# A change to a kernel

A Trainium2 kernel in raw Bass. Each change is traced through the code before it is run; then its result is given, and at the end why.

## The inputs

From the reference program:

~~~python
D_MODEL = 2048
BATCH = 1
SEQ = 256
DEPTH = 1
DEC_BATCH = 8
DEC_SEQ = 1
PAST_LEN = 2048
PAGE_SIZE = 128
N_MEM = 256
CHUNK = 128
GMLP_GROUPS = 6
GMLP_GROUP_DIM = 128
GMLP_WIDTH = GMLP_GROUPS * GMLP_GROUP_DIM
POOL_WINDOWS = (2, 4, 8, 16)
POOL_GROUPS = len(POOL_WINDOWS)
POOL_GROUP_DIM = 192
POOL_WIDTH = POOL_GROUPS * POOL_GROUP_DIM
POOL_STATE = max(POOL_WINDOWS) - 1
XA_HEADS = 4
XA_HEAD_DIM = 128
XA_WIDTH = XA_HEADS * XA_HEAD_DIM
N_BRANCHES = 3
IN_WIDTH = 2 * GMLP_WIDTH + POOL_WIDTH + XA_WIDTH + N_BRANCHES * D_MODEL
SPLITS = (GMLP_WIDTH, 2 * GMLP_WIDTH, 2 * GMLP_WIDTH + POOL_WIDTH,
          2 * GMLP_WIDTH + POOL_WIDTH + XA_WIDTH)
N_EXPERT_GROUPS = 4
EXPERTS_PER_GROUP = 8
N_EXPERTS = N_EXPERT_GROUPS * EXPERTS_PER_GROUP
TOP_K = 2
D_EXPERT = 512
EPS = 1e-6
kernel_name = "hybrid_gmlp_pool_memxattn_hmoe_step"
_drawn_inputs = setup_inputs
def setup_inputs(seed: int = 0) -> dict:
    key = jax.random.key(seed)
    ks = iter(jax.random.split(key, 48))
    f32 = jnp.float32
    def nrm(shape, scale):
        return jax.random.normal(next(ks), shape, f32) * scale
    def gain(shape):
        return 1.0 + 0.05 * jax.random.normal(next(ks), shape, f32)
    G, E = N_EXPERT_GROUPS, EXPERTS_PER_GROUP
    return {
        "x_prompt": nrm((BATCH, SEQ, D_MODEL), 1.0),
        "x_sample": nrm((DEC_BATCH, DEC_SEQ, D_MODEL), 1.0),
        "mem_prompt": nrm((BATCH, N_MEM, D_MODEL), 1.0),
        "cache_mem_k": nrm((DEPTH, DEC_BATCH, N_MEM, XA_HEADS, XA_HEAD_DIM), 1.0),
        "cache_mem_v": nrm((DEPTH, DEC_BATCH, N_MEM, XA_HEADS, XA_HEAD_DIM), 1.0),
        "state_pool": nrm((DEPTH, DEC_BATCH, POOL_STATE, POOL_WIDTH), 1.0),
        "g_mix": gain((DEPTH, D_MODEL)),
        "w_in": nrm((DEPTH, D_MODEL, IN_WIDTH), D_MODEL ** -0.5),
        "ln_v_g": gain((DEPTH, GMLP_WIDTH)),
        "ln_v_b": nrm((DEPTH, GMLP_WIDTH), 0.02),
        "w_s": nrm((DEPTH, GMLP_GROUPS, CHUNK, CHUNK), CHUNK ** -0.5),
        "b_s": gain((DEPTH, GMLP_GROUPS, CHUNK)),
        "w_pool": nrm((DEPTH, POOL_GROUPS, POOL_GROUP_DIM, POOL_GROUP_DIM), POOL_GROUP_DIM ** -0.5),
        "pool_scale": gain((DEPTH, POOL_WIDTH)),
        "g_mem": gain((DEPTH, D_MODEL)),
        "w_mkv": nrm((DEPTH, D_MODEL, 2 * XA_WIDTH), D_MODEL ** -0.5),
        "w_br_a": nrm((DEPTH, GMLP_WIDTH, D_MODEL), GMLP_WIDTH ** -0.5),
        "w_br_b": nrm((DEPTH, POOL_WIDTH, D_MODEL), POOL_WIDTH ** -0.5),
        "w_br_c": nrm((DEPTH, XA_WIDTH, D_MODEL), XA_WIDTH ** -0.5),
        "w_o": nrm((DEPTH, D_MODEL, D_MODEL), D_MODEL ** -0.5),
        "g_ffn": gain((DEPTH, D_MODEL)),
        "w_rg": nrm((DEPTH, D_MODEL, G), D_MODEL ** -0.5),
        "b_rg": nrm((DEPTH, G), 0.01),
        "w_re": nrm((DEPTH, G, D_MODEL, E), D_MODEL ** -0.5),
        "b_re": nrm((DEPTH, G, E), 0.01),
        "w_gate": nrm((DEPTH, G, E, D_MODEL, D_EXPERT), D_MODEL ** -0.5),
        "w_up": nrm((DEPTH, G, E, D_MODEL, D_EXPERT), D_MODEL ** -0.5),
        "w_down": nrm((DEPTH, G, E, D_EXPERT, D_MODEL), D_EXPERT ** -0.5),
        "g_final": gain((D_MODEL,)),
    }
def setup_inputs(seed=0):
    import zlib
    import numpy as np
    out = dict(_drawn_inputs(seed))
    spreads = {}
    factors = {'ln_v_b': 2.935, 'b_re': 8.39}
    for name, (base, spread) in spreads.items():
        noise = np.random.default_rng([zlib.crc32(name.encode()), seed]).standard_normal(out[name].shape)
        drawn = base * np.exp(spread * noise) if base else spread * noise
        out[name] = __import__('jax').numpy.asarray(drawn.astype(out[name].dtype))
    for name, factor in factors.items():
        out[name] = (out[name] * factor).astype(out[name].dtype)
    return out
~~~

## The kernel

This version passes the check below. Parts that the changes do not touch are left out, as marked.

~~~python
import concourse.bass as bass
from concourse import mybir
from contextlib import ExitStack
F32 = mybir.dt.float32
F32R = mybir.dt.float32r
BF16 = mybir.dt.bfloat16
I32 = mybir.dt.int32
ALU = mybir.AluOpType
ACT = mybir.ActivationFunctionType
AX = mybir.AxisListType
P = 128
D = 2048
# ... lines 13 to 24 left out
NG, NE = 4, 8
NX = NG * NE
# ... lines 27 to 29 left out
CAP = 32
TINY = 2.0 ** -126
EPR = 4
ROUNDS = NX // EPR
CHUNK = 4096
# ... lines 35 to 39 left out
PIECES = 2
# ... lines 41 to 63 left out
def _span(count):
    global _n
    _n += count
    return _n - count
# ... lines 68 to 86 left out
A_E = _n
# ... lines 88 to 94 left out
ACC = ((0, P, 0, P), (0, P, P, P), (S0, S0 + TS, TP - S0, S0 + TS))
# ... lines 96 to 101 left out
POOL_AT = {kk: i for i, kk in enumerate((k, kb) for k, ks in enumerate(POOL_IN) for kb in ks)}
N_PB = len(POOL_AT)
def branch_kernel(nc, io, outs):
# ... lines 105 to 108 left out
    with ctx:
        def sb(name, n, dt=F32):
            return ctx.enter_context(nc.sbuf_tensor(name, [P, n], dt))
        def sem(name):
            return ctx.enter_context(nc.semaphore(name))
# ... lines 114 to 120 left out
        npass_i = sb("npass_i", 1, I32)
        bank = [ctx.enter_context(nc.psum_tensor(f"bank{i}", [P, 512], F32)) for i in range(8)]
# ... lines 123 to 230 left out
        def weights(c, jj, e, first):
            return words(c, jj * (CHUNK // 2) + e * DE, jj * (CHUNK // 2) + (e + 1) * DE, first)
# ... lines 233 to 237 left out
        beats = view(side, at, 192).rearrange("p (t i j) -> p t i j", t=3, i=NE)
        at += 192
        duel = view(side, at, 192).rearrange("p (t i j) -> p t i j", t=3, i=NE)
        at += 192
        tie = view(side, at, NE, NE)
        at += NE * NE
# ... lines 244 to 247 left out
        sel = sel4[:, 0:96].rearrange("p (t g e) -> p t g e", t=3, g=NG)
        self_ = sel4[:, 0:96].rearrange("p (t x) -> p t x", t=3)
        at += 3 * P // 2
        lg = view(side, at, 3, 36)
        at += 108
        t32 = side[:, at:at + 96].rearrange("p (t g e) -> p t g e", t=3, g=NG)
        at += 96
        r4 = [view(side, at + 12 * i, 3, NG) for i in range(3)]
        at += 36
        r8 = [view(side, at + 24 * i, 3, NE) for i in range(6)]
# ... lines 258 to 261 left out
        r1 = [view(ring, at + 3 * i, 3) for i in range(12)]
        at += 36
        thr = view(ring, at, 9)
        at += 9
        thr2 = view(ring, at, 9)
        at += 9
        npf = view(ring, at, 2)
# ... lines 269 to 271 left out
        combx = view(side, at, 3, NX + EPR)
        comb = combx[:, :, 0:NX].rearrange("p t (g e) -> p t g e", g=NG)
        at += 108
        pos = view(side, at, 3, NX + EPR)
        at += 108
        cidx = view(side, at, CAP)
        at += CAP
# ... lines 279 to 282 left out
        Pw = side[:, at:at + 384].rearrange("p (t e c) -> p t e c", t=3, e=EPR)
# ... lines 284 to 291 left out
        xgT = view(side, 0, KT, P)
        P01 = trunk[:, CHUNK + 3 * D + KT * P:].rearrange("p (t e c) -> p t e c", t=3, e=EPR)
# ... lines 294 to 299 left out
        gains, gmixc, gmemc, gffnr = view(small, 0, 60), view(small, 0, KT), view(small, 16, KT), view(small, 32, KT)
# ... lines 301 to 319 left out
        x_in, xt_in = [sem("x0_in"), sem("x1_in")], sem("xt_in")
        first_in = [sem(f"first{i}_in") for i in range(len(FIRST_PARTS))]
        first_hi, first_lo, first_used = sem("first_hi"), sem("first_lo"), sem("first_used")
        mrow_in, mem_hi_done, mem_ready, ones_ok = sem("mrow_in"), sem("mem_hi_done"), sem("mem_ready"), sem("ones_ok")
        dg0_ready, xn_done, xn_hi_done, xn_ready, kt_ready = (
            sem("dg0_ready"), sem("xn_done"), sem("xn_hi_done"), sem("xn_ready"), sem("kt_ready"))
        gcol_in, const_in, ln_in, pool_in = sem("gcol_in"), sem("const_in"), sem("ln_in"), sem("pool_w_in")
        state_in, router_in, gfin_in = sem("state_in"), sem("router_in"), sem("gfin_in")
        cache_in = [sem(f"cache{i}_in") for i in range(6)]
        kv_out, gv_out, st_out, y_out = sem("kv_out"), sem("gv_out"), sem("st_out"), sem("y_out")
        z_ready, z_done = sem("z_ready"), sem("z_done")
        aux_ready, aux_done = sem("aux_ready"), sem("aux_done")
        br_ready, merged = sem("br_ready"), sem("merged")
        id_ok, pool_chain, rc_ok = sem("id_ok"), sem("pool_chain"), sem("rc_ok")
        act_chain, dve_chain = sem("act_chain"), sem("dve_chain")
        mem_sqrt, x_sqrt, ln_var, ln_sqrt = sem("mem_sqrt"), sem("x_sqrt"), sem("ln_var"), sem("ln_sqrt")
        ss_zero = sem("ss_zero")
        ln_done, negm_ready, exp_done = sem("ln_done"), sem("negm_ready"), sem("exp_done")
        ck_used, cv_used = sem("ck_used"), sem("cv_used")
        diff_ready, pad_ok = sem("diff_ready"), sem("pad_ok")
        s_ready, dg_ready = sem("s_ready"), sem("dg_ready")
        merge_step = sem("merge_step")
        sq_blk, sq_added, h_sqrt, sq_ready, wr_ok, sq_zero, ss_ready = (
            sem("sq_blk"), sem("sq_added"), sem("h_sqrt"), sem("sq_ready"), sem("wr_ok"), sem("sq_zero"), sem("ss_ready"))
        turned, rows_in, pos_ready = sem("turned"), sem("rows_in"), sem("pos_ready")
# ... lines 345 to 351 stand in the diff
        hi_done, lo_done, br_split, br_hi_done = sem("hi_done"), sem("lo_done"), sem("br_split"), sem("br_hi_done")
        sp_step, xcol_in = sem("sp_step"), sem("xcol_in")
        lg_exp_in, lg_exp = sem("lg_exp_in"), sem("lg_exp")
        acc_ready, x_zero = sem("acc_ready"), sem("x_zero")
        tri_ok, sel_ready, np_ready = sem("tri_ok"), sem("sel_ready"), sem("np_ready")
        e_used, p_ready, p_step, silu_done, h_ready, y_ready = (
            sem("e_used"), sem("p_ready"), sem("p_step"), sem("silu_done"), sem("h_ready"), sem("y_ready"))
        sq_done, f_var, f_sqrt, f_rms = sem("sq_done"), sem("f_var"), sem("f_sqrt"), sem("f_rms")
        cidx_step, half_full, quarter_full, spread_ok = sem("cidx_step"), sem("half_full"), sem("quarter_full"), sem("spread_ok")
        tot_ready, half_used, late_half = sem("tot_ready"), sem("half_used"), sem("late_half")
        g_ready, g_taken, half0_full = sem("g_ready"), sem("g_taken"), sem("half0_full")
        first_turned, first_taken = sem("first_turned"), sem("first_taken")
        even_turned, even_taken = sem("even_turned"), sem("even_taken")
        y_final, ya_final, fin_ready, fin_sq = (
            sem("y_final"), sem("ya_final"), sem("fin_ready"), sem("fin_sq"))
        def raw_count(n, g=0):
            return g * 64 + 16 * ((N_MKV + n) // 2 + 1)
        def lo_after(n, g=0):
            return lo_done, g * (8 * PIECES) + PIECES * (N_MKV + n + 1)
        def pair_fills(q):
            return sum(16 for k in range(q + 1) if PAIR_SLOT[k] == PAIR_SLOT[q])
        def round_fills(q):
            return sum(16 for k in range(PAIRS) if PAIR_SLOT[k] == PAIR_SLOT[q])
        units_v = dense_units.rearrange("m p n -> p m n")
        chunk_v = expert_chunks.rearrange("r c p n -> p c r n")
        pair_v = expert_chunks.rearrange("r (q t) p n -> r q (t p n)", t=2).rearrange("r q (p m) -> p q r m", p=P)
        raw = [view(ring, b * KT * P, KT, P) for b in range(2)]
        def unit_load(sp, m, b):
            sp.dma_start(raw[b].rearrange("p j c -> p (j c)").unsqueeze(1), units_v[:, m, :]).then_inc(raw_full[b], 16)
        block = ctx.enter_context(nc.Block())
        @block.sync
        def _(sp):
# ... lines 384 to 387 left out
            for i, (q, n0, n1) in enumerate(FIRST_PARTS):
# ... lines 389 to 401 left out
            row = lambda a, n: a.rearrange("(o n) -> o n", o=1).to_broadcast([n, a.shape[0]])
# ... lines 403 to 407 left out
            for n in range(6 - N_MKV, N_Z + 2):
                next_unit(N_MKV + n)
                if n in (2, 3):
# ... lines 411 to 413 left out
                    if n == 3:
                        sp.dma_start(wsT, w_s_cols).then_inc(const_in, 16)
                        sp.dma_start(bs, b_s[0].rearrange("(o g) i -> o g i", o=1).to_broadcast([P, GG, P])).then_inc(const_in, 16)
# ... lines 417 to 449 left out
                if n == 15:
                    values_load(2)
                    values_load(3)
                    sp.wait_ge(aux_ready, A_SS + 1)
# ... lines 454 to 465 left out
            def words_of(c, n0, n1, round_of, signal, first=False):
                at = place(c)[1]
                src = chunk_v[:, c, round_of, n0:n1] if c // 2 == PAIRS - 1 else pair_v[:, c // 2, round_of, at + n0:at + n1]
                sp.dma_start(words(c, n0, n1, first).rearrange("p (o n) -> p o n", o=1), src).then_inc(signal, 16)
# ... lines 470 to 494 left out
            for n in range(N_OUT - 6, N_OUT + 16):
                next_unit(N_MKV + n)
                if n == N_OUT - 6:
                    sp.wait_ge(aux_done, A_PL + 6)
                    sp.dma_start(wr, router_cols).then_inc(router_in, 16)
                    sp.dma_start(lgb[:, 0:NG], row(b_rg[0], P)).then_inc(router_in, 16)
                    sp.dma_start(lgb[:, NG:36], row(b_re[0].rearrange("g e -> (g e)"), P)).then_inc(router_in, 16)
# ... lines 502 to 512 left out
            def half_load(c, half, signal):
                words_of(c, half * (CHUNK // 2), (half + 1) * (CHUNK // 2), slice(0, 1), signal, True)
            sp.wait_ge(joint_used, 1)
# ... lines 516 to 518 left out
            sp.wait_ge(joint_used, 2)
# ... lines 520 to 523 left out
            sp.wait_ge(joint_used, 3)
# ... lines 525 to 554 left out
            sp.wait_ge(np_ready, 1)
            npass = sp.value_load(npass_i[0:1, 0:1], min_val=1, max_val=9)
            with sp.Fori(0, npass) as k:
# ... lines 558 to 581 left out
                sp.nop()
# ... lines 583 to 593 left out
        def _(pool):
# ... lines 595 to 611 left out
            pool.wait_ge(aux_ready, A_SO + 1)
            nc.gpsimd.memset(hcol[:, :, T:SLOT], 0.0).then_inc(x_zero, 1)
            pool.wait_ge(x_zero, 1)
            pool.wait_ge(gfin_in, 16)
            nc.gpsimd.tensor_copy(hcol[:, :, TP + G0], g_cols).then_inc(extra_cols, 1)
            pool.wait_ge(router_in, 48)
            nc.gpsimd.memset(side[:, 0:4 * SLOT], 0.0).then_inc(sq_zero, 1)
            nc.gpsimd.tensor_tensor(wr, wr, gffnr.unsqueeze(2).to_broadcast([P, KT, 36]), ALU.mult).then_inc(wr_ok, 1)
            pool.wait_ge(br_ready, 2 * N_GRP)
            pool.wait_ge(merged, 2 + 2 * N_GRP)
            nc.gpsimd.memset(lgT, 0.0).then_inc(lt_ok, 1)
            nc.gpsimd.tensor_tensor(fold, ident[:, 0:LG], ident[:, 64:64 + LG], ALU.add).then_inc(lt_ok, 1)
            nc.gpsimd.memset(comb, 0.0).then_inc(tri_ok, 1)
            nc.gpsimd.memset(sel4, 0.0).then_inc(tri_ok, 1)
            nc.gpsimd.iota(cidx, pattern=[[1, CAP]], base=-FAR, channel_multiplier=0,
                           allow_small_or_imprecise_dtypes=True).then_inc(tri_ok, 1)
            nc.gpsimd.iota(thr, pattern=[[CAP, 9]], base=0, channel_multiplier=0,
                           allow_small_or_imprecise_dtypes=True).then_inc(tri_ok, 1)
            nc.gpsimd.memset(ones, 1.0).then_inc(pool_chain, 1)
            nc.gpsimd.memset(tie, TINY).then_inc(pool_chain, 1)
            pool.wait_ge(pool_chain, 3)
            nc.gpsimd.affine_select(out=tri, in_=ones, compare_op=ALU.is_gt, fill=0.0, base=0,
                                    pattern=[[1, P]], channel_multiplier=-1).then_inc(pool_chain, 1)
            pool.wait_ge(pool_chain, 4)
            nc.gpsimd.affine_select(out=tri, in_=tri, compare_op=ALU.not_equal, fill=-float(FAR), base=0,
                                    pattern=[[-1, P]], channel_multiplier=1).then_inc(tri_ok, 1)
            pool.nop().then_inc(y_ready, 1)
            nc.gpsimd.affine_select(out=tie, in_=tie,
# ... lines 640 to 647 stand in the diff
                ins.then_inc(pool_chain, 1)
                pool.wait_ge(pool_chain, steps[0])
            def over(a, n):
                return a.unsqueeze(2).to_broadcast([P, 3, n])
# ... lines 652 to 657 stand in the diff
            step(G.tensor_scalar(den, dm, 1.0, None, ALU.add))
            step(G.tensor_tensor(den, den, gsum, ALU.mult))
            pool.nop().then_inc(den_ready, 1)
# ... lines 661 to 667 stand in the diff
                step(G.tensor_tensor(comb[0:p1, t0:t1], hot, esel[0:p1, t0:t1].unsqueeze(2).to_broadcast([p1, n, NG, NE]), ALU.mult))
            pool.wait_ge(p_step, 3)
            G.tensor_tensor(Pw, P01, combx[:, :, 0:EPR].unsqueeze(3).to_broadcast([P, 3, EPR, CAP]), ALU.mult).then_inc(p_ready, 1)
            G.tensor_copy(combx[:, :, NX:NX + EPR], combx[:, :, 0:EPR]).then_inc(comb_ok, 1)
        @block.scalar
        def _(act):
            act.dma_start(gains, gain_cols[:, 0:60]).then_inc(gcol_in, 16)
            chain = [0]
            def link(ins):
                chain[0] += 1
                ins.then_inc(act_chain, 1)
                act.wait_ge(act_chain, chain[0])
            def take_z(n):
                act.wait_ge(z_ready, n + 1)
                return bank[n % 2]
            def hi_piece(b, p):
                js = slice(p * KT // PIECES, (p + 1) * KT // PIECES)
                nc.scalar.activation(w_hi[b][:, js, :], raw[b][:, js, :], ACT.Copy).then_inc(hi_done, 1)
            def split_hi(b, count, used):
                act.wait_ge(raw_full[b], count)
                act.wait_ge(*used)
                for p in range(PIECES):
                    hi_piece(b, p)
            def next_hi(n):
                split_hi(n % 2, raw_count(n + 2 - N_MKV), (z_ready, n + 1))
# ... lines 693 to 697 left out
            def first_high(b, q):
                js, signal = slice(4 * q, 4 * q + 4), (first_hi, 1) if q < 3 else (hi_done, PIECES)
                nc.scalar.activation(w_hi[b][:, js, :], first_raw[b][q], ACT.Copy).then_inc(*signal)
# ... lines 701 to 769 left out
            def probs_columns(hd):
                act.wait_ge(ht_ready, hd + 1)
                if hd >= 2:
                    act.wait_ge(aux_ready, A_HO[hd - 2] + 1)
# ... lines 774 to 848 left out
            for u in range(JOINT - 2):
                split_hi(u % 2, raw_count(N_OUT + K_JOINT + u + 2), (joint_used, u + 1))
# ... lines 851 to 862 left out
            act.wait_ge(lg_exp_in, 1)
            nc.scalar.activation(r4[0], r4[0], ACT.Exp).then_inc(lg_exp, 1)
            act.wait_ge(lg_exp_in, 2)
            nc.scalar.activation(r1[5], r1[5], ACT.Exp).then_inc(lg_exp, 1)
# ... lines 867 to 872 left out
            act.wait_ge(np_ready, 1)
            npass = act.value_load(npass_i[0:1, 0:1], min_val=1, max_val=9)
            with act.Fori(0, npass) as k:
                with act.Fori(0, ROUNDS) as r:
# ... lines 877 to 879 left out
                    for n in range(4):
# ... lines 881 to 886 left out
                        for t, (p0, p1, _, _) in enumerate(ACC):
# ... lines 888 to 890 left out
                            act.wait_ge(aux_done, it * JPR + (A_E + JOB_S[n] + t + 1))
# ... lines 892 to 895 left out
            for t, (p0, p1, _, _) in enumerate(ACC):
# ... lines 897 to 907 left out
        def _(dve):
            chain = [0]
            def link(ins):
                chain[0] += 1
                ins.then_inc(dve_chain, 1)
                dve.wait_ge(dve_chain, chain[0])
            def take(job):
                dve.wait_ge(aux_ready, job + 1)
# ... lines 916 to 925 left out
            def split_lo(n, g=0, pieces=range(PIECES)):
                for p in pieces:
                    js = slice(p * KT // PIECES, (p + 1) * KT // PIECES)
                    dve.wait_ge(hi_done, g * (8 * PIECES) + (PIECES * (N_MKV + n) + p + 1))
                    V.tensor_tensor(w_lo[n % 2][:, js, :], raw[n % 2][:, js, :], w_hi[n % 2][:, js, :],
                                    ALU.subtract).then_inc(lo_done, 1)
            def mem_low(q):
                for j in range(4 * q, 4 * q + 4):
                    dve.wait_ge(mem_hi_done, j + 1)
                    V.scalar_tensor_tensor(out=mem_lo[:, j, :], in0=first_mem[q][:, j % 4, :], scalar=gmemc[:, j:j + 1],
                                           in1=mem_hi[:, j, :], op0=ALU.mult, op1=ALU.subtract).then_inc(mem_ready, 1)
            def root_diag(root, i0, i1):
                link(V.reciprocal(r_all[:, i0:i1], r_all[:, i0:i1]))
# ... lines 939 to 941 left out
            def xn_scale(q):
                ps = take(A_R)
                for j in range(4 * q, 4 * q + 4):
                    ins = V.scalar_tensor_tensor(out=xT[:, j, :], in0=xT[:, j, :], scalar=gmixc[:, j:j + 1],
                                                 in1=ps[:, 0:T], op0=ALU.mult, op1=ALU.mult)
                    if j == KT - 1:
                        ins.then_inc(aux_done, 1)
                        dve.wait_ge(aux_done, A_R + 1)
                        ins = dve.nop()
                ins.then_inc(xn_done, 1)
            def xn_low(q):
                dve.wait_ge(xn_hi_done, q + 1)
                js = slice(4 * q, 4 * q + 4)
                V.tensor_tensor(xn_lo[:, js, :], xT[:, js, :], xn_hi[:, js, :], ALU.subtract).then_inc(xn_ready, 1)
            def first_low(b, q):
                dve.wait_ge(*((first_hi, 2 * q + b + 1) if q < 3 else (hi_done, PIECES * (b + 1))))
                js, signal = slice(4 * q, 4 * q + 4), (first_lo, 1) if q < 3 else (lo_done, PIECES)
                V.tensor_tensor(w_lo[b][:, js, :], first_raw[b][q], w_hi[b][:, js, :], ALU.subtract).then_inc(*signal)
# ... lines 960 to 986 left out
            V.tensor_tensor(dg[0:TS], ident[0:TS, 0:TS].unsqueeze(1).to_broadcast([TS, GG, TS]),
                            w00[0:TS, :].unsqueeze(2).to_broadcast([TS, GG, TS]), ALU.mult).then_inc(dg_ready, 1)
# ... lines 989 to 998 left out
            V.tensor_tensor(kT, kT, ps[:, 0:NM].unsqueeze(1).to_broadcast([P, NH, NM]), ALU.mult).then_inc(aux_done, 1)
            dve.wait_ge(aux_done, A_RM + 1)
            dve.nop().then_inc(kt_ready, 1)
            split_lo(10)
            for t, (_, n) in enumerate(TILES):
# ... lines 1004 to 1010 left out
            def ln_stats(t):
# ... lines 1012 to 1014 left out
                link(V.tensor_reduce(lmu[0:n, t:t + 1], v, AX.X, ALU.add))
                link(V.tensor_scalar(lmu[0:n, t:t + 1], lmu[0:n, t:t + 1], -1.0 / BW, None, ALU.mult))
                link(V.tensor_scalar(v, v, lmu[0:n, t:t + 1], None, ALU.add))
                link(V.tensor_tensor_reduce(out=ln_sq[0:n, :], in0=v, in1=v, scale=1.0, scalar=0.0,
                                            op0=ALU.mult, op1=ALU.add, accum_out=lvar[0:n, t:t + 1]))
            def ln_apply(t):
# ... lines 1021 to 1024 left out
                ins = V.tensor_tensor(v, v, lnb[0:n, :], ALU.add)
# ... lines 1026 to 1029 left out
            def head_max(hd):
                ps = take(A_SC[hd])
                link(V.tensor_reduce(mx[:, hd, :], ps[:, :].rearrange("p (t m) -> p t m", t=2), AX.X, ALU.max))
                V.tensor_scalar(negm[:, hd, :], mx[:, hd, :], -SCALE, None, ALU.mult).then_inc(negm_ready, 1)
            def head_norm(hd):
                dve.wait_ge(exp_done, hd + 1 + (hd > 1))
                link(V.reciprocal(rs[:, hd, :], rs[:, hd, :]))
# ... lines 1037 to 1041 left out
            def sample_max():
                ps = take(A_SS)
                link(V.tensor_reduce(smx, ps[:, 0:NM], AX.X, ALU.max))
                V.tensor_scalar(snegm, smx, -SCALE, None, ALU.mult).then_inc(negm_ready, 1)
            def sample_norm():
                dve.wait_ge(exp_done, 3)
                link(V.reciprocal(srs, srs))
# ... lines 1049 to 1067 left out
            V.tensor_scalar(lvar, lvar, 1.0 / BW, EPS, ALU.mult, ALU.add).then_inc(ln_var, 1)
# ... lines 1069 to 1079 left out
            link(V.reciprocal(lvar, lvar))
# ... lines 1081 to 1087 left out
            def pool_group(g, src, other):
                w = WINDOWS[g]
                if g:
                    b0 = (1, 3, 4)[g - 1]
                    lo = w - 1
                    link(V.tensor_tensor(other[:, b0:, lo:272], src[:, b0:, lo:272], src[:, b0:, lo - w // 2:272 - w // 2],
                                         ALU.add))
# ... lines 1095 to 1097 left out
                for k, p0, p1 in pieces:
                    V.scalar_tensor_tensor(out=diff[p0:p1, k, PAD:TP], in0=src[p0:p1, k, 2 * PAD:PAD + TP], scalar=1.0 / w,
                                           in1=pT[p0:p1, k, 2 * PAD:PAD + TP], op0=ALU.mult, op1=ALU.subtract)
                    link(V.tensor_tensor(tmp16[p0:p1, :], src[p0:p1, k, PAD:2 * PAD], rc[p0:p1, g, :], ALU.mult))
                    link(V.tensor_tensor(diff[p0:p1, k, 0:PAD], tmp16[p0:p1, :], pT[p0:p1, k, PAD:2 * PAD], ALU.subtract))
                    link(V.tensor_reduce(wsum[p0:p1, :], ext[p0:p1, k, :, PAD - w:PAD], AX.X, ALU.add))
                    link(V.scalar_tensor_tensor(out=diff[p0:p1, k, TP:T], in0=wsum[p0:p1, :], scalar=1.0 / w,
                                                in1=pT[p0:p1, k, PAD + TP:PAD + T], op0=ALU.mult, op1=ALU.subtract))
# ... lines 1106 to 1114 left out
            link(V.tensor_tensor(stA[:, :, 1:272], pT[:, :, 1:272], pT[:, :, 0:271], ALU.add))
            dve.wait_ge(rc_ok, 1)
            for g, w in enumerate(WINDOWS):
                link(V.tensor_scalar(rc[:, g, :], rc[:, g, :], float(w), None, ALU.min))
            link(V.reciprocal(rc, rc))
            dve.wait_ge(ext_ready, 1)
            head_out(3)
            for t in range(2):
                for i in range(2):
                    ps, g0, n = take(A_MX + 2 * t + i), 4 * i, 4 - 2 * i
                    V.tensor_tensor(brT[:, g0:g0 + n, t * P:(t + 1) * P], ps[:, 0:n * P].rearrange("p (g i) -> p g i", g=n),
                                    bs[:, g0:g0 + n, :], ALU.add).then_inc(aux_done, 1)
            ps = take(A_MX + 4)
            V.tensor_tensor(brT[:, 0:GG, TP:T], ps[:, 0:GG * TS].rearrange("p (g t) -> p g t", g=GG),
                            bs[:, :, 0:1].to_broadcast([P, GG, TS]), ALU.add).then_inc(aux_done, 1)
# ... lines 1130 to 1143 left out
            dve.nop().then_inc(diff_ready, 1)
# ... lines 1145 to 1149 left out
            def branch_low(i):
                j0, j1 = BR_PARTS[i]
                dve.wait_ge(br_hi_done, i + 1)
                V.tensor_tensor(br_lo[:, j0:j1, :], brT[:, j0:j1, :], br_hi[:, j0:j1, :], ALU.subtract).then_inc(br_split, 1)
            def merge(g, b):
# ... lines 1155 to 1162 left out
                V.tensor_tensor(gp[:, 3, :], gp[:, 0, :], gp[:, 1, :], ALU.add).then_inc(merge_step, 1)
                dve.wait_ge(merge_step, g * 12 + (6 * b + 4))
                V.tensor_tensor(gp[:, 0, :], gp[:, 3, :], gp[:, 2, :], ALU.add).then_inc(merge_step, 1)
# ... lines 1166 to 1169 left out
                V.tensor_tensor(mg_f[:, lo_cols], gp[:, 0, :], mg_f[:, hi_cols], ALU.subtract).then_inc(merged, 1)
# ... lines 1171 to 1183 left out
            def add_residual(k):
                ps = bank[k % 2] if k < K_JOINT + 2 else bank[2 + k % 2]
                dve.wait_ge(z_ready, Z_O + k + 1)
                V.tensor_tensor(hcol[:, k, 0:T], hcol[:, k, 0:T], ps[:, 0:T], ALU.add).then_inc(z_done, 1)
            def add_squares(k):
# ... lines 1189 to 1191 left out
                V.tensor_tensor(sq_sum[:, 0:T], sq_sum[:, 0:T], sq[:, k % 2, 0:T], ALU.add).then_inc(sq_added, 1)
# ... lines 1193 to 1201 left out
            for k in range(K_JOINT + 1, KT - 1):
                add_residual(k)
                add_squares(k - 1)
            add_squares(KT - 2)
            add_residual(KT - 1)
            dve.wait_ge(z_done, Z_O + KT)
            V.tensor_tensor(sq_last[:, 0:T], hcol[:, KT - 1, 0:T], hcol[:, KT - 1, 0:T], ALU.mult).then_inc(sq_ready, 1)
            dve.wait_ge(lg_ready, KT // 2)
            dve.wait_ge(lt_ok, 1)
            V.tensor_copy(lgT[0:LG, 0:T], bank[7][0:LG, 0:T]).then_inc(lgt_ready, 1)
            dve.wait_ge(router_in, 48)
            dve.wait_ge(tri_ok, 6)
            dve.wait_ge(h_sqrt, 1)
            link(V.reciprocal(rh, rh))
            dve.wait_ge(lgs_ready, 1)
            for t in range(3):
                ins = V.scalar_tensor_tensor(out=lg[:, t, :], in0=bank[5][:, t * LG:(t + 1) * LG], scalar=rh[:, t:t + 1], in1=lgb,
                                             op0=ALU.mult, op1=ALU.add)
            link(ins)
            def over(a, n):
                return a.unsqueeze(2).to_broadcast([P, 3, n])
            def ranks(vals, n, out):
                d, ahead = (v.rearrange("p t i j -> p t (i j)")[:, :, 0:n * n].rearrange("p t (i j) -> p t i j", j=n) for v in (beats, duel))
                link(V.tensor_tensor(d, vals.unsqueeze(2).to_broadcast([P, 3, n, n]), vals.unsqueeze(3).to_broadcast([P, 3, n, n]),
                                     ALU.subtract))
# ... lines 1227 to 1233 stand in the diff
            link(V.tensor_tensor(t32, lg[:, :, NG:36].rearrange("p t (g e) -> p t g e", g=NG),
                                 ohg.unsqueeze(3).to_broadcast([P, 3, NG, NE]), ALU.mult))
            esel, oh1, oh2, rank, e2, t8 = r8
            link(V.tensor_reduce(esel, t32.rearrange("p t g e -> p t e g"), AX.X, ALU.add))
            ranks(esel, NE, rank)
            link(V.tensor_scalar(t8, rank, 2.0, None, ALU.is_lt))
            for p1, t0, t1 in ((P, 0, 2), (TS, 2, 3)):
                n = t1 - t0
                hot = ohg[0:p1, t0:t1].unsqueeze(3).to_broadcast([p1, n, NG, NE])
                V.tensor_tensor(sel[0:p1, t0:t1], hot, t8[0:p1, t0:t1].unsqueeze(2).to_broadcast([p1, n, NG, NE]),
# ... lines 1244 to 1285 stand in the diff
                with dve.Fori(0, ROUNDS) as r:
                    it = k * ROUNDS + r
                    def add(n, job):
                        for t, (p0, p1, _, _) in enumerate(ACC):
                            dve.wait_ge(aux_ready, it * JPR + (A_E + job + t + 1))
# ... lines 1291 to 1296 stand in the diff
                        dve.wait_ge(aux_ready, it * JPR + (A_E + q + 1))
                        if q == 7:
                            V.tensor_copy(slot_rms, bank[6][:, 2 * P:2 * P + 1])
                        V.tensor_scalar(xgT[:, 2 * q + 1, :], bank[6][:, 0:P], gffnr[:, 2 * q + 1:2 * q + 2], None,
                                        ALU.mult).then_inc(aux_done, 1)
                    dve.wait_ge(acc_ready, 2)
                    for t, (p0, p1, _, _) in enumerate(ACC):
                        dve.wait_ge(aux_ready, it * JPR + (A_E + JOB_LATE + t + 1))
                        V.tensor_copy(acc(t, 3 * 512, D), like(t, bank[2 + t][p0:p1, :])).then_inc(aux_done, 1)
                    dve.wait_ge(e_used, it * CPR + (CREDIT + SPARED + 1))
                    dve.wait_ge(aux_ready, it * JPR + (A_E + JOB_PW + 1))
                    V.tensor_copy(PwT, bank[7 - JOB_PW % 2][:, 0:T]).then_inc(aux_done, 1)
                    dve.wait_ge(p_ready, 1)
                    slot_hot(pos[:, :, bass.ds(r * EPR + EPR, EPR)], it + 4)
                    dve.wait_ge(comb_ok, 1)
                    slot_weights(bass.ds(r * EPR + EPR, EPR))
                    for q in range(3):
                        dve.wait_ge(g_ready, it * 4 + (q + 1))
                        V.tensor_copy(g_sb[:, q * 512:(q + 1) * 512], bank[6 + q % 2][:, :]).then_inc(g_taken, 1)
                    dve.wait_ge(silu_done, it + 1)
                    dve.wait_ge(e_used, it * CPR + (CREDIT + 16))
                    V.scalar_tensor_tensor(out=h.rearrange("s j p -> s (j p)"), in0=bank[1][:, :], scalar=slot_rms, in1=hs,
                                           op0=ALU.mult, op1=ALU.mult).then_inc(h_ready, 1)
                    dve.wait_ge(aux_ready, it * JPR + (A_E + JOB_H + 1))
                    V.tensor_copy(hT.rearrange("p j s -> p (j s)"), bank[7 - JOB_H % 2][:, :]).then_inc(aux_done, 1)
                    take_gather(0, it * JPR, JOB_NEXT)
                    dve.wait_ge(sq_done, it * 9 + 1)
                    add(0, JOB_S[0])
                    add(1, JOB_S[1])
                    add(2, JOB_S[2])
                V.tensor_scalar(cidx, cidx, float(CAP), None, ALU.add).then_inc(cidx_step, 1)
                dve.wait_ge(cidx_step, k + 1)
            dve.wait_ge(sq_done, npass * (9 * ROUNDS) + 1)
            link(V.tensor_reduce(ss_most, ssh4[:, :, 0:3], AX.X, ALU.add))
            V.tensor_scalar(ss_most, ss_most, EPS, None, ALU.add).then_inc(f_var, 1)
            for t, (p0, p1, _, _) in enumerate(ACC):
                V.tensor_tensor(acc(t, 0, 1024), acc(t, 0, 1024), like(t, g_sb[p0:p1, 0:1024]), ALU.mult)
            dve.wait_ge(g_ready, npass * (4 * ROUNDS))
            for t, (p0, p1, _, _) in enumerate(ACC):
                link(V.tensor_tensor(acc(t, 1024, 1536), acc(t, 1024, 1536), like(t, bank[0][p0:p1, :]), ALU.mult))
            def root(t):
                p0, p1, _, _ = ACC[t]
                dve.wait_ge(f_sqrt, t + 1)
                V.reciprocal(rx[p0:p1, t:t + 1], rx[p0:p1, t:t + 1]).then_inc(f_rms, 1)
# ... lines 1341 to 1343 left out
            def scale_last(t):
                p0, p1, _, _ = ACC[t]
# ... lines 1346 to 1357 left out
        def _(pe):
# ... lines 1359 to 1379 left out
            def in_parts(signal, count):
                def rows(j):
                    if j % count == 0:
                        pe.wait_ge(signal, j // count + 1)
# ... lines 1384 to 1406 left out
            def spread(base, parts, jobs=1):
# ... lines 1408 to 1410 left out
                ins.then_inc(aux_ready, jobs)
            def scores(hd):
# ... lines 1413 to 1415 left out
                ins.then_inc(aux_ready, 1)
# ... lines 1417 to 1425 left out
            def head(hd):
# ... lines 1427 to 1430 left out
                ins.then_inc(aux_ready, 1)
# ... lines 1432 to 1460 left out
            for _ in range(WARM):
# ... lines 1462 to 1473 left out
            for t, (t0, cnt) in enumerate(TILES):
                for i in range(2):
# ... lines 1476 to 1478 left out
                    ins.then_inc(aux_ready, 1)
# ... lines 1480 to 1488 left out
            sample_scores(ss, 6, TS).then_inc(aux_ready, 1)
# ... lines 1490 to 1498 left out
            ins.then_inc(aux_ready, 1)
# ... lines 1500 to 1508 left out
            sample_values(so, 6, TS).then_inc(aux_ready, 1)
# ... lines 1510 to 1515 left out
            tr(ps[:, 0:P], so_sb, ident[:, :]).then_inc(aux_ready, 1)
# ... lines 1517 to 1520 left out
            for t in range(2):
                for i in range(2):
# ... lines 1523 to 1526 left out
                    ins.then_inc(aux_ready, 1)
# ... lines 1528 to 1531 left out
            ins.then_inc(aux_ready, 1)
            for n in range(18, N_Z):
                blk(n)
            def pooled():
# ... lines 1536 to 1538 left out
                for k in (0, 3):
# ... lines 1540 to 1544 left out
                    mm(low[:, 0:T], block[0, 1][0:half], d[1][0:half], start=False, stop=True).then_inc(aux_ready, 1)
# ... lines 1546 to 1548 left out
                    mm(mid[half:P, 0:T], block[1, 2][:, half:P], d[2], start=False, stop=True).then_inc(aux_ready, 2)
# ... lines 1550 to 1552 left out
            def branches(g):
                pe.wait_ge(br_split, 3)
                for b in range(2):
                    pe.wait_ge(merged, g * 2 + (b + 1))
                    for i, (k0, k1) in enumerate(((0, 6), (6, 12), (12, 16))):
# ... lines 1558 to 1591 left out
            for u in range(JOINT):
                b, lo = u % 2, lo_after(N_OUT + K_JOINT + u)
                for i in range(JOINT):
# ... lines 1595 to 1600 left out
                    for jj in range(QUARTER):
                        j, at = QUARTER * u + jj, QUARTER * i + jj
                        if u == JOINT - 1 and i == JOINT - 1 and jj == 2:
# ... lines 1604 to 1609 left out
                    elif i == JOINT - 1:
                        ins.then_inc(joint_used, 1)
# ... lines 1612 to 1642 left out
            mm(ps[:, 0:3 * NX], tri, sel4[:, 0:3 * NX], start=True, stop=False)
            for u in range(2):
                ins = mm(ps[:, (u + 1) * NX:3 * NX].rearrange("p (t x) -> p t x", x=NX), ones,
                         self_[:, u, :].unsqueeze(1).to_broadcast([P, 2 - u, NX]), start=False, stop=u == 1)
            ins.then_inc(pos_ready, 1)
            for u in range(3):
                ins = mm(bank[4][:, 0:NX], ones, self_[:, u, :], start=u == 0, stop=u == 2)
            ins.then_inc(tot_ready, 1)
            turn(TURNED_AHEAD)
            pe.wait_ge(rows_in, 2)
            def gather(q, base, job):
                pe.wait_ge(aux_done, base + (A_E + job - 1))
                ps = bank[7 - job % 2]
                for jj in range(2):
                    for t in range(3):
                        n = (P, P, KS)[t]
                        ins = mm(ps[:, jj * P:(jj + 1) * P], xr[0:n, t, 2 * q + jj, :], P01f[0:n, t, :],
                                 start=t == 0, stop=t == 2)
                ins.then_inc(aux_ready, 1)
# ... lines 1662 to 1671 left out
            for jj, (b, signal) in enumerate(((7, first_turned), (5, aux_ready))):
                for t in range(3):
                    pe.wait_ge(p_step, t + 1)
                    n = (P, P, KS)[t]
                    ins = mm(bank[b][:, 0:P], xr[0:n, t, jj, :], P01f[0:n, t, :], start=t == 0, stop=t == 2)
                ins.then_inc(signal, 1)
            pe.wait_ge(half0_full, 48)
            pe.wait_ge(rows_in, 9)
            pe.wait_ge(first_taken, 1)
            def blocks(v):
                return v.rearrange("p (j c) -> p j c", c=P)
            def expert_round(it, first):
                def eaux(q):
                    pe.wait_ge(aux_done, it * JPR + (A_E + q - 1))
                    return bank[7 - q % 2]
                def scatter_late():
                    pe.wait_ge(y_ready, it * 4 + 1)
                    if first:
                        for t, (_, _, _, cnt) in enumerate(ACC):
                            mm(blocks(bank[2 + t][0:cnt, :]), ident[:, 0:cnt], xr[:, t, 12:16, :], start=True, stop=True).then_inc(aux_ready, 1)
                        return
                    for t, (_, _, t0, cnt) in enumerate(ACC):
                        mm(bank[2 + t][0:cnt, :], PwT[:, t0:t0 + cnt], y[:, 1, :], start=False,
                           stop=True).then_inc(aux_ready, 1)
# ... lines 1696 to 1703 left out
                def scatter(n):
                    for t, (_, _, t0, cnt) in enumerate(ACC):
# ... lines 1706 to 1708 left out
                        mm(ps[0:cnt, :], PwT[:, t0:t0 + cnt], y[:, n % 2, :], start=True, stop=True).then_inc(aux_ready, 1)
                for c in range(CPR):
# ... lines 1711 to 1714 left out
                    if 1 <= c < 8:
                        pe.wait_ge(aux_done, it * JPR + (A_E + c))
# ... lines 1717 to 1720 left out
                        ins.then_inc(aux_ready, 1)
# ... lines 1722 to 1725 left out
                    if c == 8:
                        ps = eaux(JOB_PW)
                        pe.wait_ge(p_ready, it + 1)
                        for t, (t0, cnt) in enumerate(TILES):
                            ins = tr(ps[:, t0:t0 + cnt], Pwf[0:cnt, t, :], ident[0:cnt, 0:cnt])
                        ins.then_inc(aux_ready, 1)
                    if c == 0:
                        pe.wait_ge(aux_done, it * JPR + (A_E + JOB_NEXT + 1 - JPR))
                    elif c < 8:
                        pe.wait_ge(even_taken, it * 7 + c)
                    if c == 17:
                        pe.wait_ge(p_step, it + 4)
# ... lines 1738 to 1740 left out
                    if c == 19:
                        pe.wait_ge(aux_done, it * JPR + (A_E + JOB_LATE + 3))
                        last_columns(0)
                    if c == 14:
                        pe.wait_ge(spread_ok, 2)
                        pe.wait_ge(aux_done, it * JPR + (A_E + JOB_PW + 1))
# ... lines 1747 to 1755 left out
                    if c == 16:
# ... lines 1757 to 1760 left out
                        ins.then_inc(aux_ready, 1)
                        pe.wait_ge(aux_done, it * JPR + (A_E + JOB_H + 1))
# ... lines 1763 to 1768 left out
                    for jj in range(2):
                        if jj and c == 0 and first:
                            pe.wait_ge(first_taken, 2)
                        elif jj and c < 8:
                            pe.wait_ge(aux_done, it * JPR + (A_E + c + 1))
                        if jj and c == CPR - 1:
                            last_columns(2)
                            for half, arrived in enumerate((half_full, quarter_full)):
                                pe.wait_ge(arrived, it * 16 + 16)
                                part = words(c, (2 + half) * (CHUNK // 4), (3 + half) * (CHUNK // 4), first)
                                part = part.rearrange("p (e n) -> p e n", e=EPR)
                                for e in range(EPR):
                                    sl = slice(e * CAP, (e + 1) * CAP)
# ... lines 1782 to 1784 left out
                        for e in range(EPR):
                            sl = slice(e * CAP, (e + 1) * CAP)
                            if c < 16:
                                j = 2 * (c % 8) + jj
                                ins = mm(bank[c // 8][sl, :], xgT[:, j, sl], weights(c, jj, e, first), start=j == 0, stop=j == KT - 1)
                            else:
                                n, j = (c - 16) // 2, 2 * (c % 2) + jj
                                ins = mm(bank[2 + n][sl, :], hT[:, j, sl], weights(c, jj, e, first),
                                         start=j == 0, stop=j == 3)
                        if first and jj == 0 and c < HALVED:
# ... lines 1795 to 1797 left out
            pe.wait_ge(np_ready, 1)
            npass = pe.value_load(npass_i[0:1, 0:1], min_val=1, max_val=9)
# ... lines 1800 to 1802 left out
            for t, (_, _, t0, cnt) in enumerate(ACC):
# ... lines 1804 to 1808 left out
def pack_experts(w_gate, w_up, w_down):
    import numpy as np
    out = np.empty((ROUNDS, CPR, P, CHUNK), np.float32)
    into = out.reshape(ROUNDS, CPR, P, 2, EPR, DE)
    for i, w in enumerate((w_gate, w_up)):
        w = np.asarray(w).reshape(ROUNDS, EPR, KT // 2, 2, P, DE)
        into[:, 8 * i:8 * i + 8] = w.transpose(0, 2, 4, 3, 1, 5)
    w = np.asarray(w_down).reshape(ROUNDS, EPR, 2, 2, P, 4, 512)
    into[:, 16:].reshape(ROUNDS, 4, 2, P, 2, EPR, 512)[:] = w.transpose(0, 5, 2, 4, 3, 1, 6)
    ends = out[:, CPR - 1, :, CHUNK // 2:]
    halves = ends.reshape(ROUNDS, P, EPR, 2, 256).transpose(0, 1, 3, 2, 4)
    out[:, CPR - 1, :, CHUNK // 2:] = np.ascontiguousarray(halves).reshape(ROUNDS, P, CHUNK // 2)
    for q in range(PAIRS - 1):
        order = slice(None, None, -1) if HIGH_FIRST[PAIR_SLOT[q]] else slice(None)
        both = out[:, 2 * q:2 * q + 2][:, order].transpose(0, 2, 1, 3)
# ... lines 1824 to 1866 left out
def pool_blocks(w_pool):
# ... lines 1868 to 1871 left out
    blocks = [full[kb * P:(kb + 1) * P, k * P:(k + 1) * P] for k, ks in enumerate(POOL_IN) for kb in ks]
# ... lines 1873 to 1880 left out
def router_columns(w_rg, w_re):
    import numpy as np
    both = np.concatenate([np.asarray(w_rg)[0], np.asarray(w_re)[0].transpose(1, 0, 2).reshape(D, NX)], axis=1)
    return np.ascontiguousarray(both.reshape(KT, P, NG + NX).transpose(1, 0, 2))
def kernel(**inputs):
# ... lines 1886 to 1905 left out
    for i, shape in enumerate(_OUTS):
# ... lines 1907 to 1909 left out
    res = [_np.asarray(r.results[0][f"out_{i}"]).reshape(shape) for i, shape in enumerate(_OUTS)]
# ... lines 1911 to 1914 left out
~~~

## The check

Each version is built for the chip and then run in the instruction-level simulator with its race detector on. The run must end, and the outputs must be finite and agree with the reference within bounds. A version can fail by a data race, a semaphore race, a deadlock, NaN or inf, wrong values, a read of memory that it has not written, or a refusal by the build. The simulator fills memory that was never written with NaN and refuses most reads of bytes that still belong to an earlier tile.

## Change 1, to the kernel above

~~~diff
--- before.py
+++ after.py
@@ -345,7 +345,8 @@
         extra_cols = sem("extra_cols")
         lt_ok, lgt_ready, lgs_ready = sem("lt_ok"), sem("lgt_ready"), sem("lgs_ready")
         lg_ready, ht_ready, ht_done = sem("lg_ready"), sem("ht_ready"), sem("ht_done")
-        joint_used, comb_ok, den_ready, den_inverse = sem("joint_used"), sem("comb_ok"), sem("den_ready"), sem("den_inverse")
+        joint_used, comb_ok, den_ready, den_inverse, oh_ready = (
+            sem("joint_used"), sem("comb_ok"), sem("den_ready"), sem("den_inverse"), sem("oh_ready"))
         pads_ok, qp_ready, u_used, ext_ready = sem("pads_ok"), sem("qp_ready"), sem("u_used"), sem("ext_ready")
         wsT_ok, zero_ok = sem("wsT_ok"), sem("zero_ok")
         raw_full = [sem("raw0_full"), sem("raw1_full")]
@@ -640,8 +641,9 @@
                                     compare_op=ALU.is_ge, fill=0.0, base=0, pattern=[[-1, NE], [1, NE]],
                                     channel_multiplier=0).then_inc(tri_ok, 1)
             G = nc.gpsimd
-            gexp, ohg, gsum, dm, den = r4[0], r4[1], r1[2], r1[5], r1[6]
-            esel, oh1, oh2, _, e2, _ = r8
+            gexp, ohg, halves, gmax, gsum, m1, m2, dm, den, inverse = r4[0], r4[1], r4[2], r1[0], r1[2], r1[3], r1[4], r1[5], r1[6], r1[7]
+            esel, oh1, oh2, two, e2, four = r8
+            gl = lg[:, :, 0:NG]
             steps = [4]
             def step(ins):
                 steps[0] += 1
@@ -652,6 +654,19 @@
             for i, (k0, k1) in enumerate(((0, K_JOINT), (K_JOINT, KT))):
                 pool.wait_ge(z_done, Z_O + k1)
                 G.tensor_copy(hcol[:, k0:k1, TP + S0:TP + S0 + TS], hcol[:, k0:k1, TP:T]).then_inc(extra_cols, 1)
+            pool.wait_ge(oh_ready, 1)
+            step(G.tensor_tensor(halves, ohg, gl, ALU.mult))
+            step(G.tensor_tensor(two[:, :, 0:2], halves[:, :, 0:2], halves[:, :, 2:4], ALU.add))
+            step(G.tensor_tensor(gmax, two[:, :, 0], two[:, :, 1], ALU.add))
+            step(G.tensor_tensor(gexp, gl, over(gmax, NG), ALU.subtract))
+            pool.nop().then_inc(lg_exp_in, 1)
+            for oh, m in ((oh1, m1), (oh2, m2)):
+                step(G.tensor_tensor(e2, oh, esel, ALU.mult))
+                step(G.tensor_tensor(four[:, :, 0:4], e2[:, :, 0:4], e2[:, :, 4:8], ALU.add))
+                step(G.tensor_tensor(two[:, :, 0:2], four[:, :, 0:2], four[:, :, 2:4], ALU.add))
+                step(G.tensor_tensor(m, two[:, :, 0], two[:, :, 1], ALU.add))
+            step(G.tensor_tensor(dm, m2, m1, ALU.subtract))
+            pool.nop().then_inc(lg_exp_in, 1)
             pool.wait_ge(lg_exp, 2)
             step(G.tensor_tensor(r4[2][:, :, 0:2], gexp[:, :, 0:2], gexp[:, :, 2:4], ALU.add))
             step(G.tensor_tensor(gsum, r4[2][:, :, 0], r4[2][:, :, 1], ALU.add))
@@ -661,7 +676,7 @@
             step(G.tensor_tensor(e2, oh2, over(dm, NE), ALU.mult))
             step(G.tensor_tensor(esel, oh1, e2, ALU.add))
             pool.wait_ge(den_inverse, 1)
-            step(G.tensor_tensor(esel, esel, over(den, NE), ALU.mult))
+            step(G.tensor_tensor(esel, esel, over(inverse, NE), ALU.mult))
             for p1, t0, t1 in ((P, 0, 2), (TS, 2, 3)):
                 n = t1 - t0
                 hot = ohg[0:p1, t0:t1].unsqueeze(3).to_broadcast([p1, n, NG, NE])
@@ -1227,7 +1242,7 @@
                 link(V.tensor_tensor(ahead, d, tie[:, 0:n, 0:n].unsqueeze(1).to_broadcast([P, 3, n, n]), ALU.is_ge))
                 link(V.tensor_reduce(out, ahead, AX.X, ALU.add))
             gl = lg[:, :, 0:NG]
-            gmax, km, gsum, m1, m2, dm, den, w1, w2 = r1[0], r1[1], r1[2], r1[3], r1[4], r1[5], r1[6], r1[7], r1[8]
+            den, inverse = r1[6], r1[7]
             ohg = r4[1]
             ranks(gl, NG, r4[2])
             link(V.tensor_scalar(ohg, r4[2], 1.0, None, ALU.is_lt))
@@ -1244,42 +1259,33 @@
                                 ALU.mult).then_inc(sel_ready, 1)
             dve.wait_ge(sel_ready, 2)
             link(V.tensor_scalar(oh1, rank, 1.0, None, ALU.is_lt))
-            link(V.tensor_tensor(oh2, t8, oh1, ALU.subtract))
+            V.tensor_tensor(oh2, t8, oh1, ALU.subtract).then_inc(oh_ready, 1)
             dve.wait_ge(pos_ready, 1)
             ps_pos = bank[6][:, 0:96].rearrange("p (t x) -> p t x", t=3)
             for t in range(3):
                 V.tensor_tensor(P01[:, t], ps_pos[:, t, 0:EPR].unsqueeze(2).to_broadcast([P, EPR, CAP]),
                                 cidx.unsqueeze(1).to_broadcast([P, EPR, CAP]), ALU.is_equal).then_inc(p_step, 1)
-            link(V.tensor_reduce(gmax, gl, AX.X, ALU.max))
-            V.tensor_tensor(r4[0], gl, over(gmax, NG), ALU.subtract).then_inc(lg_exp_in, 1)
+            dve.wait_ge(tot_ready, 1)
+            V.tensor_reduce(npf[:, 0:1], bank[4][:, 0:NX], AX.X, ALU.max).then_inc(aux_done, 1)
+            dve.wait_ge(aux_done, A_E + 1)
+            link(V.tensor_scalar(thr2, thr, npf[:, 0:1], None, ALU.is_lt))
+            link(V.tensor_reduce(npf[:, 1:2], thr2, AX.X, ALU.add))
+            V.tensor_copy(npass_i[:, :], npf[:, 1:2]).then_inc(np_ready, 1)
             for jj, (b, signal, count) in enumerate(((7, first_turned, 1), (5, aux_ready, A_E + 1))):
                 dve.wait_ge(signal, count)
                 V.tensor_scalar(xgT[:, jj, :], bank[b][:, 0:P], gffnr[:, jj:jj + 1], None, ALU.mult).then_inc(first_taken, 1)
-            link(V.tensor_tensor(e2, oh1, esel, ALU.mult))
-            link(V.tensor_reduce(m1, e2, AX.X, ALU.add))
-            link(V.tensor_tensor(e2, oh2, esel, ALU.mult))
             def slot_hot(places, count):
                 V.tensor_tensor(P01, places.unsqueeze(3).to_broadcast([P, 3, EPR, CAP]),
                                 cidx.unsqueeze(1).unsqueeze(1).to_broadcast([P, 3, EPR, CAP]), ALU.is_equal).then_inc(p_step, 1)
                 dve.wait_ge(p_step, count)
             def slot_weights(e0):
                 V.tensor_tensor(Pw, P01, combx[:, :, e0].unsqueeze(3).to_broadcast([P, 3, EPR, CAP]), ALU.mult).then_inc(p_ready, 1)
-            link(V.tensor_reduce(m2, e2, AX.X, ALU.add))
-            V.tensor_tensor(dm, m2, m1, ALU.subtract).then_inc(lg_exp_in, 1)
             link(V.tensor_copy(pos[:, :, 0:NX], ps_pos))
-            dve.wait_ge(tot_ready, 1)
-            V.tensor_reduce(npf[:, 0:1], bank[4][:, 0:NX], AX.X, ALU.max).then_inc(aux_done, 1)
-            dve.wait_ge(aux_done, A_E + 1)
-            link(V.tensor_scalar(thr2, thr, npf[:, 0:1], None, ALU.is_lt))
-            link(V.tensor_reduce(npf[:, 1:2], thr2, AX.X, ALU.add))
-            V.tensor_copy(npass_i[:, :], npf[:, 1:2]).then_inc(np_ready, 1)
             def take_gather(q, base, job):
                 dve.wait_ge(aux_ready, base + (A_E + job + 1))
                 V.tensor_tensor(xgT[:, 2 * q:2 * q + 2, :], bank[7 - job % 2][:, 0:2 * P].rearrange("p (j t) -> p j t", j=2),
                                 gffnr[:, 2 * q:2 * q + 2].unsqueeze(2).to_broadcast([P, 2, P]), ALU.mult).then_inc(aux_done, 1)
             link(V.tensor_scalar(pos[:, :, NX:NX + EPR], pos[:, :, 0:EPR], -float(CAP), None, ALU.add))
-            dve.wait_ge(den_ready, 1)
-            V.reciprocal(den, den).then_inc(den_inverse, 1)
             dve.wait_ge(np_ready, 1)
             npass = dve.value_load(npass_i[0:1, 0:1], min_val=1, max_val=9)
             with dve.Fori(0, npass) as k:
@@ -1291,6 +1297,9 @@
                             xv = acc(t, n * 512, (n + 1) * 512)
                             V.tensor_tensor(xv, xv, like(t, bank[7 - (job + t) % 2][p0:p1, :]), ALU.add).then_inc(aux_done, 1)
                     for q in range(1, 8):
+                        if q == 4:
+                            dve.wait_ge(den_ready, 1)
+                            V.reciprocal(inverse, den).then_inc(den_inverse, 1)
                         dve.wait_ge(even_turned, it * 7 + q)
                         V.tensor_scalar(xgT[:, 2 * q, :], bank[7][:, 0:P], gffnr[:, 2 * q:2 * q + 1], None,
                                         ALU.mult).then_inc(even_taken, 1)
~~~

### Trace

1. Hunks in order.
- Semaphores: `oh_ready` added.
- Pool names: `gexp, ohg, halves, gmax, gsum, m1, m2, dm, den, inverse` are views of r4 and r1. `two` is r8[3] and `four` is r8[5]. `gl` is a slice of `lg`.
- Pool body: after `oh_ready`, 13 `step` operations compute gmax, gexp, m1, m2 and dm, with two nops that increment `lg_exp_in`.
- Pool multiply: `esel` is scaled by `inverse` (r1[7]) instead of `den`.
- DVE names: only `den, inverse` are kept.
- DVE prologue: `oh2` now signals `oh_ready`. The gmax/m1/m2/dm operations are removed. The npf block (bank 4, `aux_done`, `np_ready`) moves ahead of the two `first_taken` operations, and so ahead of `link(V.tensor_copy(pos[:, :, 0:NX], ps_pos))`, which reads bank 6. The reciprocal is removed.
- DVE loop: at q == 4 of each round, `dve.wait_ge(den_ready, 1)` and `V.reciprocal(inverse, den)`.

2. Pool chain count: does `step` start at the right value? `pool.wait_ge(pool_chain, 4)` is passed before `steps = [4]`, and each step adds one and waits for it. The 13 new steps run 5 to 17, in order. `over` is defined above the new code.

3. Are the inputs of the new Pool steps ready? `ohg`, `esel`, `oh1` and `lg` are written under DVE `link`, which waits for completion. `oh2` carries `oh_ready` on the instruction itself. `two` overwrites `rank`, last read by the linked `oh1`. `four` overwrites `t8`, read by the `sel` operations (`dve.wait_ge(sel_ready, 2)`) and by `oh2`. All of these finish before `oh_ready` reaches 1.

4. Do the nops signal too early? The Trainium skill's PSUM page says that a nop's increment is no completion signal. Here each nop follows a `step` whose own wait on `pool_chain` has passed, so gexp has landed before `lg_exp_in` reaches 1 and dm before it reaches 2. ACT then runs Exp on r4[0] and r1[5]. Between the two signals Pool touches neither r4[0] nor r1[5] until the `dm` write, which ACT reads only at 2.

5. Operand legality: the new Pool instructions use `lg`, r4, r8 and r1, which are views of `side` and `ring`, both sliced as SBUF work areas. None reads a bank.

6. Does xgT overwrite something that Pool still reads? `xgT` is `side` words 0 to 2047. Pool already read `ohg` (r4[1]) and `esel` after `den_inverse` while the first round wrote xgT j = 2 to 15, so these two lie outside those words if the passing version was race-free. `lg` starts 108 + 96 = 204 words before r4[0], so even at worst it begins at word 1844, which is xgT j = 14. That is written at q = 7, after the q == 4 wait on `den_ready`, which follows every Pool read of `gl`. This is closed.

7. Does the repeated reciprocal break a reader? Round 0: DVE waits for `den_ready`, writes `inverse`, and `den_inverse` becomes 1. Pool multiplies, builds comb, and increments `comb_ok`. DVE waits for `comb_ok` later in round 0, so round 1's rewrite of `inverse` follows Pool's read. The wait for `den_inverse` at 1 can be met only by the first increment. The destination is separate from `den`, so repetition does not invert back. However, r1 is a view of `ring`. Whether later expert chunks land on those words depends on `place` and the load lines, which are left out, so this stays open.

8. Does waiting at q == 4 deadlock? Pool's path to `den_ready` needs `oh_ready` and `lg_exp` at 2. Both come from work ahead of the DVE loop or from ACT's prologue, so no cycle shows in the printed lines.

9. Moved npf block: is its input ready? PE increments `tot_ready` just after `pos_ready`, with only matmuls between, so DVE cannot stall there. `thr` is covered by `tri_ok` at 6. The `aux_done` count is unchanged in total: the reduce still brings it to A_E + 1. Only its position has changed.

10. What did A_E + 1 promise before? The old DVE order was: two `first_taken` operations, links, `link(V.tensor_copy(pos[:, :, 0:NX], ps_pos))`, then the reduce with `.then_inc(aux_done, 1)`. The link waits for completion, so `aux_done >= A_E + 1` also meant that `ps_pos = bank[6][:, 0:96]` had been read for the last time. In the new order the reduce comes first and the bank 6 copy comes after both `first_taken` operations.

11. Who relies on A_E + 1? In PE round 0, c = 1 has `pe.wait_ge(aux_done, it * JPR + (A_E + c))`, which is A_E + 1, followed by a block ending in `ins.then_inc(aux_ready, 1)`. That brings `aux_ready` to A_E + 2. DVE's q = 1 waits for A_E + q + 1 = A_E + 2 and reads `bank[6][:, 0:P]`. The matmul lines themselves are left out, but the consumer names the bank: this job fills bank 6, over columns 0 to 95, on all partitions.

12. Does any other printed wait hold that bank 6 write back? PE at c = 0 waits for `first_taken` at 2 before jj = 1. New DVE order: the second `first_taken` operation, then the pos copy, so that signal comes before the copy. The wait on `even_taken` at c = 1, which would follow the copy, stands below the bank 6 block in the c body. `p_step` at 3 and `pos_ready` also precede the copy. Weight arrival waits come from DMAs. Nothing printed orders the copy before PE's write.

13. Consequence by hand: DVE raises `aux_done` to A_E + 1, finishes jj = 0 and jj = 1, and starts the pos copy. PE, released by `first_taken` = 2, finishes c = 0 and enters c = 1 with its wait already satisfied, then writes bank 6. If the copy is late, `pos` holds gathered activations. If the accesses overlap, the Trainium skill's PSUM page makes a TensorE write against a VectorE read of one bank and quadrant a collision. Middle trips (c = 4 waits A_E + 4, which follows DVE's read at q = 3) remain ordered, as does c = 7; only c = 1 of round 0 loses its guard.

14. Weighing: the missing order in step 12 holds on every schedule, and it is met at the first round's c = 1. The `ring` question of step 7 would arise later and cannot be decided. No wrong count or cycle was found. The forecast is an unordered access pair on bank 6, the DVE read of `ps_pos` against PE's first odd gather.

Verdict before the run: it fails with a data race (chance of passing: 8 in 100).

### Result

The version failed with a data race.

~~~text
PsumBankConflict: PSUM bank conflict (core 0): PE WRITE(bank6) and the earlier DVE READ(bank6) both use PSUM bank 6, partitions 0-31, and nothing orders them: the earlier instruction is DVE instruction #583 and engine PE is only synchronized with DVE instructions through #582.
Prior Instruction I-2384 : DVE TensorCopy out=[dt.float32@side_set+12396:[[21520, 128], [36, 3], [1, 32]]] in=[dt.float32@bank6_set:[[512, 128], [1, 96]]]  update:S[dve_chain]++1
Current Instruction I-6189 :  PE Matmult out=[dt.float32@bank6_set:[[512, 128], [1, 128]]] in=[dt.float32@trunk_set+12288:[[12672, 128], [1, 128]], dt.float32@x_all_set+1152:[[6144, 128], [1, 128]]] start_tensor_calc=True stop_tensor_calc=False tile_size=(128, 128) tile_position=(0, 0) 
~~~

## Trying a fix

Steps 10 to 13 found this fault. DVE instruction #583, I-2384, is the `ps_pos` copy, which reads `bank6` columns 0 to 95; I-6189 is PE's write to that bank. PE is synchronized only through #582, the second `first_taken` operation; `aux_done`, which now precedes the copy, no longer covers it.

~~~diff
--- before.py
+++ after.py
@@ -1267,4 +1267,5 @@
                                 cidx.unsqueeze(1).to_broadcast([P, EPR, CAP]), ALU.is_equal).then_inc(p_step, 1)
             dve.wait_ge(tot_ready, 1)
+            link(V.tensor_copy(pos[:, :, 0:NX], ps_pos))
             V.tensor_reduce(npf[:, 0:1], bank[4][:, 0:NX], AX.X, ALU.max).then_inc(aux_done, 1)
             dve.wait_ge(aux_done, A_E + 1)
@@ -1281,5 +1282,4 @@
             def slot_weights(e0):
                 V.tensor_tensor(Pw, P01, combx[:, :, e0].unsqueeze(3).to_broadcast([P, 3, EPR, CAP]), ALU.mult).then_inc(p_ready, 1)
-            link(V.tensor_copy(pos[:, :, 0:NX], ps_pos))
             def take_gather(q, base, job):
                 dve.wait_ge(aux_ready, base + (A_E + job + 1))
~~~

The linked copy now completes before the reduce can raise `aux_done` to A_E + 1, so PE's wait at c = 1 covers the bank 6 read again. Pool's work and the early npf block stay as changed. `pos_ready` and `tot_ready` are already awaited, and no count changes. The remaining risk is the reciprocal repeated every round: `inverse` lies in `ring`, and later expert loads may reach its words through left-out lines. Chance of passing: 77 in 100.

The patched version passed the check.

The pass confirms that the bank 6 order is restored, so the patch cures the fault; the patched version was not run on a chip. The early npf block and Pool's work stay. Given up is the copy's place behind both `first_taken` operations, which now wait for it. By the same order, placing the copy just ahead of `dve.wait_ge(tot_ready, 1)` would serve too. The `ring` risk, resting on left-out lines, did not appear.

## Why change 1 failed

The rule is that a semaphore count vouches only for what is ordered before its increment. Before the change, the linked copy stood ahead of the reduce that raises `aux_done`, and link waits for completion, so that count also vouched for the bank 6 read.

The deciding order is the code's; the conflict rule is the message's and the Trainium skill's PSUM page's. By that page, a TensorE write overlapping a VectorE read of one bank and quadrant raises `PSUM_COLLISION` and can give wrong data, so a chip is exposed. Whether the two overlap there depends on timing (not run).

The trace in hindsight. The forecast was right. Steps 10 to 12 decided it: the old meaning of A_E + 1, its consumer at c = 1, and the absence of another wait.

Step 11 is false in "this job fills bank 6, over columns 0 to 95". The job writes columns 0 to 127, as `bank[6][:, 0:P]` and the message's `[1, 128]` show; 0 to 95 is the range of the `ps_pos` read. The step inferred the bank from its reader because the matmul lines are left out; the message confirms it.

Step 6 is off in "even at worst it begins at word 1844". Its evidence is Pool's later reads of `ohg`, which is r4[1], 12 words after r4[0]. That bounds `lg` at 2048 - 12 - 204 = 1832, which is still in xgT j = 14, so its conclusion stands.

Step 7 left open whether later chunks land on `inverse` in `ring`, resting on left-out lines. The patched version keeps the repeated reciprocal, so its run shows no such fault in the simulator.

To carry over. When an instruction carrying a semaphore increment is moved ahead of another on the same engine, list every earlier access that the increment also vouched for, and check that each later access, on any engine, that conflicts with one of them is still ordered after it, above all where TensorE refills a PSUM bank that was read.
